# A change to a kernel

A Trainium2 kernel in Tile. Each change is traced through the code before it is run; then its result is given, and at the end why.

## The inputs

From the reference program:

~~~python
D_MODEL = 2048
BATCH = 1
SEQ = 128
DEPTH = 1
DEC_BATCH = 1
DEC_SEQ = 256
PAST_LEN = 128
GRID_W = 64
GLA_HEADS = 4
GLA_DK = 128
GLA_DV = 256
GLA_KEY_WIDTH = GLA_HEADS * GLA_DK
GLA_VAL_WIDTH = GLA_HEADS * GLA_DV
GLA_RANK = 16
GLA_TAU = 16.0
FOURIER_GROUPS = 4
FOURIER_GROUP_DIM = 256
FOURIER_WIDTH = FOURIER_GROUPS * FOURIER_GROUP_DIM
IN_COLS = 2 * GLA_KEY_WIDTH + 2 * GLA_VAL_WIDTH + 2 * GLA_RANK + FOURIER_WIDTH
FFN_HIDDEN = ((8 * D_MODEL + 3 * 256 - 1) // (3 * 256)) * 256
N_MOD = 6
EPS = 1e-6
kernel_name = "hybrid_gla_fnet_diffusion_step"
_drawn_inputs = setup_inputs
def setup_inputs(seed: int = 0) -> dict:
    key = jax.random.key(seed)
    ks = jax.random.split(key, 32)
    f32 = jnp.float32
    nrm = lambda i, shape, s: (jax.random.normal(ks[i], shape, f32) * s)
    gain = lambda i, shape: 1.0 + 0.05 * jax.random.normal(ks[i], shape, f32)
    st_shape = (DEC_BATCH, DEPTH, GLA_HEADS, GLA_DK, GLA_DV)
    return {
        'x_prompt': nrm(0, (BATCH, SEQ, D_MODEL), 1.0),
        'x_sample': nrm(1, (DEC_BATCH, DEC_SEQ, D_MODEL), 1.0),
        'state_gla_fwd': nrm(2, st_shape, 1.0),
        'state_gla_bwd': nrm(3, st_shape, 1.0),
        'c': nrm(4, (DEC_BATCH, D_MODEL), 1.0),
        'c_ctx': nrm(5, (D_MODEL,), 1.0),
        'w_ada': nrm(6, (DEPTH, D_MODEL, N_MOD * D_MODEL), D_MODEL ** -0.5),
        'b_ada': nrm(7, (DEPTH, N_MOD * D_MODEL), 0.02),
        'norm_pre_mix': gain(8, (DEPTH, D_MODEL)),
        'norm_post_mix': gain(9, (DEPTH, D_MODEL)),
        'norm_pre_ffn': gain(10, (DEPTH, D_MODEL)),
        'norm_post_ffn': gain(11, (DEPTH, D_MODEL)),
        'w_in': nrm(12, (DEPTH, D_MODEL, IN_COLS), D_MODEL ** -0.5),
        'w_a2_fwd': nrm(13, (DEPTH, GLA_RANK, GLA_KEY_WIDTH), GLA_RANK ** -0.5),
        'b_a_fwd': nrm(14, (DEPTH, GLA_KEY_WIDTH), 0.1),
        'w_a2_bwd': nrm(15, (DEPTH, GLA_RANK, GLA_KEY_WIDTH), GLA_RANK ** -0.5),
        'b_a_bwd': nrm(16, (DEPTH, GLA_KEY_WIDTH), 0.1),
        'gla_out_norm': gain(17, (DEPTH, GLA_HEADS, GLA_DV)),
        'w_br_gla': nrm(18, (DEPTH, GLA_VAL_WIDTH, D_MODEL), GLA_VAL_WIDTH ** -0.5),
        'w_br_four': nrm(19, (DEPTH, FOURIER_WIDTH, D_MODEL), FOURIER_WIDTH ** -0.5),
        'w_gate': nrm(20, (DEPTH, D_MODEL, 2 * D_MODEL), D_MODEL ** -0.5),
        'b_gate': nrm(21, (DEPTH, 2 * D_MODEL), 0.02),
        'w_out': nrm(22, (DEPTH, D_MODEL, D_MODEL), D_MODEL ** -0.5),
        'w_ffn_gate': nrm(23, (DEPTH, D_MODEL, FFN_HIDDEN), D_MODEL ** -0.5),
        'w_ffn_up': nrm(24, (DEPTH, D_MODEL, FFN_HIDDEN), D_MODEL ** -0.5),
        'w_ffn_down': nrm(25, (DEPTH, FFN_HIDDEN, D_MODEL), FFN_HIDDEN ** -0.5),
    }
def setup_inputs(seed=0):
    import zlib
    import numpy as np
    out = dict(_drawn_inputs(seed))
    spreads = {}
    factors = {'state_gla_fwd': 6.813, 'state_gla_bwd': 6.951, 'gla_out_norm': 3.031, 'b_gate': 8.0}
    for name, (base, spread) in spreads.items():
        noise = np.random.default_rng([zlib.crc32(name.encode()), seed]).standard_normal(out[name].shape)
        drawn = base * np.exp(spread * noise) if base else spread * noise
        out[name] = __import__('jax').numpy.asarray(drawn.astype(out[name].dtype))
    for name, factor in factors.items():
        out[name] = (out[name] * factor).astype(out[name].dtype)
    return out
~~~

## The kernel

This version passes the check below. Parts that the changes do not touch are left out, as marked.

~~~python
import math
from contextlib import ExitStack
import numpy as np
import concourse.bass as bass
import concourse.tile as tile
from concourse import mybir
from concourse._compat import with_exitstack
from concourse.masks import make_identity
F32 = mybir.dt.float32
F32R = mybir.dt.float32r
U32 = mybir.dt.uint32
AF = mybir.ActivationFunctionType
ALU = mybir.AluOpType
PSUM = bass.MemoryType.PSUM
DRAM = bass.MemoryType.DRAM
P = 128
D = 2048
KT = D // P
TC = 128
TL = 256
T = TC + TL
CH = 64
NH = 4
DK = 128
DV = 256
TAU = 16.0
EPS = 1e-6
FF = 5632
FT = FF // P
FC = 4
NFC = FT // FC
# ... lines 32 to 40 stand in the diff
def _constants():
    c = np.zeros((P, NC), np.float32)
    j = np.arange(P)[:, None]
    i = np.arange(P)[None, :]
    same = (j // CH) == (i // CH)
    c[:, 0:128] = (same & (j <= i)) / TAU
# ... lines 47 to 54 stand in the diff
        c[:, C_SELR + 32 * k + k] = 1.0
    ch = np.arange(256)[:, None]
    jj = np.arange(128)[None, :]
    cos = np.cos(2 * np.pi * ((ch * jj) % 256) / 256.0)
    sin = np.sin(2 * np.pi * ((ch * jj) % 256) / 256.0)
    cos2 = cos.copy()
    cos2[:, 0:1] = np.cos(np.pi * ch)
# ... lines 62 to 70 left out
            c[:, base + k * w : base + (k + 1) * w] = m.reshape(kk, P, n).transpose(1, 0, 2).reshape(P, w)
    return c
@with_exitstack
def tile_step(ctx: ExitStack, tc: tile.TileContext, a, o):
    nc = tc.nc
    PE, ACT, DVE, POOL, SP = nc.tensor, nc.scalar, nc.vector, nc.gpsimd, nc.sync
# ... lines 77 to 83 stand in the diff
    spad = const.tile([P, KT, 32], F32, name="spad")
    POOL.memset(spad, 0.0)
    cols = const.tile([P, 6, KT], F32, name="cols_b")
    norms = const.tile([P, 4, KT], F32, name="norms")
    bgate = const.tile([P, 32], F32, name="bgate")
    gnorm = const.tile([P, 8], F32, name="gnorm")
    eps_t = const.tile([P, 1], F32, name="eps_t")
    ones = const.tile([P, P], F32, name="ones")
    POOL.memset(eps_t, EPS)
    POOL.memset(ones, 1.0)
    ident = const.tile([P, P], F32, name="ident")
    make_identity(nc, ident)
    A = {}
    def alloc_A():
        return (
            actp.tile([P, KT, T], F32R, tag="A_hi", name="A_hi"),
            actp.tile([P, KT, T], F32R, tag="A_lo", name="A_lo"),
# ... lines 101 to 107 stand in the diff
        ACT.copy(hi, raw)
        DVE.tensor_sub(lo, raw, hi.bitcast(F32))
        return hi, lo
    def gemm(dst, w, x, kts, n=P, n0=0, k0=0, first=True, last=True):
        for k in range(kts):
            for j, (wi, xi) in enumerate(((0, 0), (0, 1), (1, 0))):
                PE.matmul(
# ... lines 115 to 127 stand in the diff
                nxt[0] += 1
        for gs, body in units:
            body(lambda: ready.pop(0), feed)
    def proj(pool, x, dst):
        def body(take, feed):
            p = pool.tile([P, T], F32, tag="mm", name="pmm")
            for g in range(2):
# ... lines 135 to 149 stand in the diff
        xn = lambda k: xn2[k // 8][:, k % 8, :]
        for q in range(4):
# ... lines 152 to 160 stand in the diff
        ACT.activation(spad[:, :, 0:2], cond, AF.Silu)
# ... lines 162 to 200 stand in the diff
                    op0=ALU.mult, op1=ALU.add,
# ... lines 202 to 229 stand in the diff
        lr = pg.tile([33, T], F32, name="lr")
# ... lines 231 to 236 stand in the diff
                for t in range(3):
                    PE.transpose(kr[:, t, :], kT[:, h, t * P : (t + 1) * P], ident)
                krs = pg.tile([P, 3, P], F32, tag="krs", name="krs")
                ACT.copy(krs, kr)
                yield
                qin, kout, atts, dec, ebs = [], [], [], [], []
                for d in range(2):
                    z = pss.tile([P, 3, P], F32, tag="side", name="z")
                    for t in range(3):
                        c0 = d * 512 + h * P
# ... lines 247 to 258 stand in the diff
                    DVE.tensor_sub(lal, la, lah.bitcast(F32))
                    yield
                    bT = pss.tile([P, T], F32, tag="side", name="bT")
                    for t in range(3):
                        for j, l in enumerate((lah, lal)):
                            PE.matmul(
                                bT[:, t * P : (t + 1) * P], l[:, t, :], tri[:, d * P : (d + 1) * P],
                                start=j == 0, stop=j == 1,
                            )
                    sx = pss.tile([P, 3, P], F32, tag="side", name="sx")
                    for j, l in enumerate((lah, lal)):
# ... lines 270 to 349 stand in the diff
                    yield
            rs = pg.tile([P, 3, 4], F32, name="rs")
            ACT.activation(rs, ss, AF.Sqrt, bias=eps_t[:, 0:1], scale=1.0 / DV)
            DVE.reciprocal(rs, rs)
            for t in range(3):
                for h in range(NH):
                    z = on[:, t, h * DV : (h + 1) * DV]
                    DVE.tensor_scalar_mul(z, z, rs[:, t, h : h + 1])
                yield
        to = lambda dst: proj(psm, hT, dst)
# ... lines 360 to 363 left out
        def gate(i):
            def f(p):
                g = pg.tile([P, T], F32, tag="gz", name="gz", bufs=2)
                ACT.activation(g, p, AF.Identity, bias=bgate[:, i : i + 1])
                SP.dma_start(gates_d[i], g)
            return f
        def gcol(i):
            def f(p):
                g = pg.tile([P, T], F32, tag="gs", name="gs", bufs=2)
                ACT.activation(g, p, AF.Silu)
                g2 = pg.tile([P, T], F32, tag="gs2", name="gs2", bufs=2)
                DVE.tensor_scalar_mul(g2, g, gnorm[:, i : i + 1])
                pt = pss.tile([P, T], F32, tag="side", name="pt")
                for t in range(3):
                    PE.transpose(pt[:, t * P : (t + 1) * P], on[:, t, i * P : (i + 1) * P], ident)
                og = pg.tile([P, T], F32, tag="og", name="og", bufs=2)
                DVE.tensor_mul(og, g2, pt)
                ACT.copy(oT[0][:, i, :], og)
                DVE.tensor_sub(oT[1][:, i, :], og, oT[0][:, i, :].bitcast(F32))
            return f
        win = lambda i: two(a["w_in"], i)
# ... lines 385 to 439 stand in the diff
    )
    with ExitStack() as s:
        pc = s.enter_context(tc.tile_pool(name="pc", bufs=1))
        psm = s.enter_context(tc.tile_pool(name="psmC", bufs=3, space=PSUM))
        pss = s.enter_context(tc.tile_pool(name="pssC", bufs=4, space=PSUM))
        cd = pc.tile([P, NC - C_CSR], F32, name="cd")
        SP.dma_start(cd, a["consts"][:, C_CSR:NC])
# ... lines 447 to 452 left out
                    px = pss.tile([P, 384], F32, tag="side", name="px")
# ... lines 454 to 461 left out
                    pf = pss.tile([P, T], F32, tag="side", name="pf")
# ... lines 463 to 478 left out
            g = pc.tile([P, T], F32, tag="gate", name="gate", bufs=2)
# ... lines 480 to 486 left out
                p = psm.tile([P, T], F32, tag="mm", name="pmm")
# ... lines 488 to 493 left out
        def branch_b(i):
            def body(take, feed):
# ... lines 496 to 499 left out
                p = psm.tile([P, T], F32, tag="mm", name="pmm")
                gemm(p, take(), fT, 8)
                feed()
                y = pc.tile([P, T], F32, tag="yb", name="yb", bufs=2)
                DVE.tensor_mul(y, g, p)
                DVE.tensor_add(y, y, mA[i])
# ... lines 506 to 512 stand in the diff
        ga = lambda i: ([a["w_br_gla"][i]], branch_a(i))
        gb = lambda i: ([a["w_br_four"][i]], branch_b(i))
        df = dft()
        def side():
            while next(df, 1) is None:
                for _ in range(2):
# ... lines 519 to 526 stand in the diff
        rest = []
        for i in range(KT):
            rest.append(gb(i))
            if i + LEAD < KT:
                rest.append(ga(i + LEAD))
        run(rest, ada)
    mT = mg["T"]
    segs = ((0, TC, 0), (TC, T, 1))
# ... lines 535 to 597 stand in the diff
                ACT.activation(sg, p, AF.Silu)
                st["sg"] = sg
            def up_dst(j):
                def dst(p):
                    if "h" not in st:
                        st["h"] = (
# ... lines 604 to 610 stand in the diff
                    DVE.tensor_sub(hl[:, j, :], hf, hh[:, j, :].bitcast(F32))
                return dst
# ... lines 613 to 637 stand in the diff
        sts = [{} for _ in range(NFC)]
        for c in range(NFC + 1):
            if c < NFC:
# ... lines 641 to 661 stand in the diff
    return w.reshape(k // (P * kg), kg, P, m // n, n).transpose(3, 0, 2, 1, 4).reshape(m // n, -1, P, G)
def kernel(**inputs):
    import concourse.bacc as _bacc
    import concourse.tile as _tile
    from concourse import mybir as _mybir
    from concourse.bass_utils import run_bass_kernel_spmd as _run
    x = {k: np.asarray(v) for k, v in inputs.items()}
# ... lines 669 to 686 left out
    a2 = np.zeros((33, 1024), np.float32)
# ... lines 688 to 692 left out
    d["w_gate"] = _tiles(x["w_gate"][0])
    d["w_br_gla"] = _tiles(x["w_br_gla"][0])[:, 0]
    order = np.concatenate([np.arange(128), [128], np.arange(255, 128, -1)])
    order = (np.arange(4)[:, None] * 256 + order[None]).ravel()
    d["w_br_four"] = _tiles(x["w_br_four"][0][order])[:, 0]
    d["w_out"] = _tiles(x["w_out"][0])
    d["w_g"] = _tiles(x["w_ffn_gate"][0])
    d["w_u"] = _tiles(x["w_ffn_up"][0])
# ... lines 701 to 721 left out
~~~

## The check

Each version is built for the chip and then run in the instruction-level simulator with its race detector on. The run must end, and the outputs must be finite and agree with the reference within bounds. A version can fail by a data race, a semaphore race, a deadlock, NaN or inf, wrong values, a read of memory that it has not written, or a refusal by the build. The simulator fills memory that was never written with NaN and refuses most reads of bytes that still belong to an earlier tile. Tile gives a tile its slot at its first write; tiles of one tag take their slots in the order in which the code first writes them, while other ready work may be reordered; a deadlock over slots is found when the kernel is built. The race detector takes semaphore waits and drains, with what follows from them, as order. Queue order serves between TensorE's matmuls and transposes, except in the row-tile case below; on another engine it does not order a compute instruction's write after an earlier compute instruction's read, whatever the distance. It also counts as data races, when nothing orders them, two engines on one PSUM bank and 32-partition quadrant, reads included; two matmuls from different row tiles of one tiling mode into one bank and quadrant; and two Pool instructions in which different Q7 cores both read or both write the same 16 partitions, the cores being counted from each operand's start partition. A wait on an engine's compute instruction covers its earlier compute instructions. Most reads of SBUF or PSUM bytes last written under another tensor's name are refused, padding included.

## Change 1, to the kernel above

~~~diff
--- before.py
+++ after.py
@@ -32,9 +32,9 @@
 G = 1024
 C_TRI = 0
 C_MASK = 512
-C_SELS = 768
-C_SELR = 770
-C_CSR = 834
+C_SELS = 640
+C_SELR = C_SELS + 2
+C_CSR = C_SELR + 64
 C_CT = C_CSR + 768
 C_LT = C_CT + 384
 NC = C_LT + 3 * 512
@@ -47,8 +47,9 @@
     c[:, 128:256] = (same & (j >= i)) / TAU
     c[:, 256:384] = (same & (j > i)) / TAU
     c[:, 384:512] = (same & (j < i)) / TAU
-    c[:, C_MASK : C_MASK + 128] = same & (j <= i)
-    c[:, C_MASK + 128 : C_MASK + 256] = same & (j >= i)
+    jc, ic = j % CH, np.arange(CH)[None, :]
+    c[:, C_MASK : C_MASK + CH] = jc <= ic
+    c[:, C_MASK + CH : C_MASK + 2 * CH] = jc >= ic
     r = np.arange(P)
     for k in range(2):
         c[:, C_SELS + k] = (r % 32) == k
@@ -77,7 +78,7 @@
     ctx.enter_context(nc.allow_non_contiguous_dma(reason="small column loads"))
     const = ctx.enter_context(tc.tile_pool(name="const", bufs=1))
     actp = ctx.enter_context(tc.tile_pool(name="actp", bufs=1))
-    wp = ctx.enter_context(tc.tile_pool(name="wp", bufs=3))
+    wp = ctx.enter_context(tc.tile_pool(name="wp", bufs=4))
     dram = ctx.enter_context(tc.tile_pool(name="dram", bufs=1, space=DRAM))
     cond = const.tile([P, KT, 2], F32, name="cond")
     SP.dma_start(cond, a["cond"])
@@ -101,7 +102,7 @@
         )
     hT = alloc_A()
     def prep(src):
-        raw = wp.tile([P, G], F32, tag="raw", name="raw")
+        raw = wp.tile([P, G], F32, tag="raw", name="raw", bufs=2)
         hi = wp.tile([P, G], F32R, tag="whi", name="whi")
         lo = wp.tile([P, G], F32R, tag="wlo", name="wlo")
         SP.dma_start(raw, src)
@@ -115,13 +116,22 @@
                     dst, w[wi][:, k * n + n0 : k * n + n0 + P], x[xi][:, k0 + k, :],
                     start=first and k == 0 and j == 0, stop=last and k == kts - 1 and j == 2,
                 )
-    AHEAD = 2
-    def run(units, side=None, steps=1):
+    AHEAD = 3
+    def paced(gen, rate):
+        due = 0.0
+        while True:
+            due += rate
+            while due >= 1.0:
+                due -= 1.0
+                if next(gen, 1) is not None:
+                    return
+            yield
+    def run(units, side=None):
         srcs = [g for u in units for g in u[0]]
         ready = [prep(g) for g in srcs[:AHEAD]]
         nxt = [len(ready)]
         def feed():
-            for _ in range(steps if side is not None else 0):
+            if side is not None:
                 next(side, None)
             if nxt[0] < len(srcs):
                 ready.append(prep(srcs[nxt[0]]))
@@ -135,15 +145,43 @@
                 gemm(p, take(), x, 8, k0=8 * g, first=g == 0, last=g == 1)
                 feed()
             dst(p)
+        body.dst = dst
         return body
     def two(w, i):
         return [w[i, 0], w[i, 1]]
+    def add_sq(pool, total, src, first):
+        if first:
+            ACT.activation(total, src, AF.Square)
+            return
+        sq = pool.tile([P, T], F32, tag="sq", name="sq")
+        ACT.activation(sq, src, AF.Square)
+        DVE.tensor_add(total, total, sq)
+    def tok_sum(dst, src):
+        for t in range(3):
+            PE.matmul(dst[:, t : t + 1], src[:, t * P : (t + 1) * P], ones[:, 0:1], start=True, stop=True)
+    def rsqrt(dst, src, scale):
+        ACT.activation(dst, src, AF.Sqrt, bias=eps_t[:, 0:1], scale=scale)
+        DVE.reciprocal(dst, dst)
+    def rows(pool, dst, r):
+        dg = pool.tile([P, T], F32, tag="diag", name="diag", bufs=1)
+        for t in range(3):
+            DVE.tensor_scalar_mul(dg[:, t * P : (t + 1) * P], ident, r[:, t : t + 1])
+        PE.matmul(dst, ones, dg, start=True, stop=True)
+    msx = const.tile([P, 3], F32, name="msx")
     vrow = actp.tile([P, 3, 1024], F32, tag="B_hi", name="vrow")
     mods = const.tile([P, 6, KT, 2], F32, name="mods")
     with ExitStack() as s:
         pa = s.enter_context(tc.tile_pool(name="pa", bufs=1))
         pb = s.enter_context(tc.tile_pool(name="pb", bufs=2))
         ps = s.enter_context(tc.tile_pool(name="psA", bufs=1, space=PSUM))
+        cst = pa.tile([P, 66], F32, name="cstA")
+        SP.dma_start(cst, a["consts"][:, C_SELS : C_SELS + 66])
+        SP.dma_start(cols, a["b_ada"])
+        slabs = {}
+        def load_slab(kb):
+            slabs[kb] = pb.tile([P, KT, 256], F32, tag="slab", name="slab", bufs=3)
+            SP.dma_start(slabs[kb], a["w_ada1"][kb])
+        load_slab(0)
         xn2 = (
             actp.tile([P, 8, T], F32, tag="C_hi", name="xn0"), actp.tile([P, 8, T], F32, tag="C_lo", name="xn1"),
         )
@@ -152,9 +190,6 @@
             SP.dma_start(
                 xn2[q // 2][:, 4 * (q % 2) : 4 * (q % 2) + 4, :], a["xT"][:, 4 * q : 4 * q + 4, :],
             )
-        cst = pa.tile([P, 66], F32, name="cstA")
-        SP.dma_start(cst, a["consts"][:, C_SELS : C_SELS + 66])
-        SP.dma_start(cols, a["b_ada"])
         SP.dma_start(norms, a["norms"])
         SP.dma_start(bgate, a["b_gate"])
         SP.dma_start(gnorm, a["gnorm"])
@@ -162,39 +197,58 @@
         bsc1 = const.tile([P, 2, KT], F32, name="bsc1")
         DVE.tensor_scalar_add(bsc1[:, 0, :], cols[:, 1, :], 1.0)
         DVE.tensor_scalar_add(bsc1[:, 1, :], cols[:, 4, :], 1.0)
-        pada = ps.tile([P, 512], F32, name="pada")
+        pv = [ps.tile([P, 512], F32, name=f"pv{i}") for i in range(6)]
+        pgv = ps.tile([P, 2, 256], F32, name="pgv")
+        pmod = ps.tile([P, 2, 4], F32, name="pmod")
+        qs = pa.tile([P, T], F32, name="qsA")
         for k in range(KT):
-            sq = pb.tile([P, T], F32, tag="sq", name="sq", bufs=2)
-            ACT.activation(sq, xn(k), AF.Square)
-            PE.matmul(pada[:, 0:T], ones, sq, start=k == 0, stop=k == KT - 1)
+            add_sq(pb, qs, xn(k), k == 0)
+        tok_sum(pmod[:, 0, 0:3], qs)
+        DVE.tensor_scalar_mul(msx, pmod[:, 0, 0:3], 1.0 / D)
+        r0 = pa.tile([P, 3], F32, name="r0")
+        rsqrt(r0, msx, 1.0)
+        rows(pb, pv[5][:, 0:T], r0)
         rstd = pa.tile([P, T], F32, name="rstdA")
-        ACT.activation(rstd, pada[:, 0:T], AF.Sqrt, bias=eps_t[:, 0:1], scale=1.0 / D)
-        DVE.reciprocal(rstd, rstd)
-        pv = [ps.tile([P, 512], F32, name=f"pv{i}") for i in range(6)]
-        pmod = ps.tile([P, 512], F32, name="pmod")
+        ACT.copy(rstd, pv[5][:, 0:T])
+        def vprod(kb, w):
+            js = ((0, w[0]), (0, w[1]), (1, w[0]))
+            tg = [(t, g) for t in range(3) for g in range(2)]
+            if kb < KT - 1:
+                order = [(j, t, g) for j in range(3) for t, g in tg]
+            else:
+                order = [(j, t, g) for t, g in tg for j in range(3)]
+            for j, t, g in order:
+                x_, w_ = js[j]
+                PE.matmul(
+                    pv[2 * t + g], hT[x_][:, kb, t * P : (t + 1) * P], w_[:, g * 512 : (g + 1) * 512],
+                    start=kb == 0 and j == 0, stop=kb == KT - 1 and j == 2,
+                )
+        prev = None
         for kb in range(KT):
-            slab = pb.tile([P, KT, 256], F32, tag="slab", name="slab", bufs=3)
-            SP.dma_start(slab, a["w_ada1"][kb])
-            wvh, wvl = prep(a["w_v"][kb])
+            if kb:
+                load_slab(kb)
+            slab = slabs.pop(kb)
+            wv = prep(a["w_v"][kb])
             for k in range(KT):
                 q = 32 * (k % 4)
                 PE.matmul(
-                    pada[q : q + 32, 0:256], spad[:, k, :], slab[:, k, :], start=k < 4, stop=k >= KT - 4,
+                    pgv[q : q + 32, kb % 2, :], spad[:, k, :], slab[:, k, :], start=k < 4, stop=k >= KT - 4,
                 )
             ev = pb.tile([P, 256], F32, tag="ev", name="ev")
-            ACT.copy(ev, pada[:, 0:256])
+            ACT.copy(ev, pgv[:, kb % 2, :])
+            pm = pmod[:, kb % 2, :]
             for m in range(2):
                 PE.matmul(
-                    pmod[:, 2 * m : 2 * m + 2], ev[:, m * P : (m + 1) * P], cst[:, 0:2], start=True, stop=True,
+                    pm[:, 2 * m : 2 * m + 2], ev[:, m * P : (m + 1) * P], cst[:, 0:2], start=True, stop=True,
                 )
-            DVE.tensor_scalar_add(mods[:, 0, kb, :], pmod[:, 0:2], cols[:, 0, kb : kb + 1])
+            DVE.tensor_scalar_add(mods[:, 0, kb, :], pm[:, 0:2], cols[:, 0, kb : kb + 1])
             DVE.tensor_scalar(
-                mods[:, 1, kb, :], pmod[:, 2:4], bsc1[:, 0, kb : kb + 1], norms[:, 0, kb : kb + 1],
+                mods[:, 1, kb, :], pm[:, 2:4], bsc1[:, 0, kb : kb + 1], norms[:, 0, kb : kb + 1],
                 op0=ALU.add, op1=ALU.mult,
             )
-            hx = pb.tile([P, T], F32, tag="hx", name="hx", bufs=2)
+            hx = pb.tile([P, T], F32, tag="hx", name="hx")
             DVE.tensor_mul(hx, xn(kb), rstd)
-            hf = pb.tile([P, T], F32, tag="hf", name="hf", bufs=2)
+            hf = pb.tile([P, T], F32, tag="hf", name="hf")
             for lo, hi, c in ((0, TC, 0), (TC, T, 1)):
                 DVE.tensor_scalar(
                     hf[:, lo:hi], hx[:, lo:hi], mods[:, 1, kb, c : c + 1], mods[:, 0, kb, c : c + 1],
@@ -202,28 +256,66 @@
                 )
             ACT.copy(hT[0][:, kb, :], hf)
             DVE.tensor_sub(hT[1][:, kb, :], hf, hT[0][:, kb, :].bitcast(F32))
-            for j, (x_, w_) in enumerate(((0, wvh), (0, wvl), (1, wvh))):
-                for t in range(3):
-                    for g in range(2):
-                        PE.matmul(
-                            pv[2 * t + g], hT[x_][:, kb, t * P : (t + 1) * P], w_[:, g * 512 : (g + 1) * 512],
-                            start=kb == 0 and j == 0, stop=kb == KT - 1 and j == 2,
-                        )
+            if prev is not None:
+                vprod(kb - 1, prev)
+            prev = wv
+        vprod(KT - 1, prev)
         for t in range(3):
             for g in range(2):
-                ACT.copy(vrow[:, t, g * 512 : (g + 1) * 512], pv[2 * t + g])
+                (DVE.tensor_copy if g else ACT.copy)(vrow[:, t, g * 512 : (g + 1) * 512], pv[2 * t + g])
+    selr = const.tile([P, 64], F32, name="selr")
+    SP.dma_start(selr, a["consts"][:, C_SELR : C_SELR + 64])
+    adap = ctx.enter_context(tc.tile_pool(name="adap", bufs=1))
+    psa = {}
+    def ada_rest(todo):
+        for m in todo:
+            for half in range(2):
+                acc = adap.tile([P, 2, 1024], F32, tag="adacc", name="adacc")
+                for k in range(KT):
+                    w = adap.tile([P, 1024], F32, tag="adaw", name="adaw", bufs=2)
+                    SP.dma_start(w, a["w_ada"][m - 2, half, k])
+                    for c in range(2):
+                        if k == 0:
+                            DVE.tensor_scalar_mul(acc[:, c, :], w, spad[:, k, c : c + 1])
+                        else:
+                            DVE.scalar_tensor_tensor(
+                                acc[:, c, :], w, spad[:, k, c : c + 1], acc[:, c, :], op0=ALU.mult, op1=ALU.add,
+                            )
+                    yield
+                pr = psa["p"].tile([P, 256], F32, tag="side", name="pr")
+                for c in range(2):
+                    for j in range(4):
+                        PE.matmul(
+                            pr[32 * j : 32 * j + 32, :], selr[:, 32 * c : 32 * c + 32],
+                            acc[:, c, j * 256 : (j + 1) * 256], start=c == 0, stop=c == 1,
+                        )
+                ev = adap.tile([P, 256], F32, tag="adev", name="adev")
+                ACT.copy(ev, pr)
+                pt = psa["p"].tile([P, 2, P], F32, tag="side", name="ptm")
+                for b in range(2):
+                    PE.transpose(pt[:, b, :], ev[:, b * P : (b + 1) * P], ident)
+                src = pt.rearrange("p b (j r) -> p j b r", r=32)
+                mh = mods[:, m, 8 * half : 8 * half + 8, :]
+                for c in range(2):
+                    DVE.tensor_copy(mh[:, :, c].rearrange("p (j b) -> p j b", b=2), src[:, :, :, c])
+                bc = lambda v: v[:, 8 * half : 8 * half + 8].unsqueeze(2).to_broadcast([P, 8, 2])
+                DVE.tensor_add(mh, mh, bc(bsc1[:, 1, :] if m == 4 else cols[:, m, :]))
+                w1 = {2: 1, 4: 2, 5: 3}.get(m)
+                if w1 is not None:
+                    DVE.tensor_mul(mh, mh, bc(norms[:, w1, :]))
     gates_d = dram.tile([32, P, T], F32, name="gates_d")
     with ExitStack() as s:
         pg = s.enter_context(tc.tile_pool(name="pg", bufs=1))
         psm = s.enter_context(tc.tile_pool(name="psmB", bufs=3, space=PSUM))
         pss = s.enter_context(tc.tile_pool(name="pssB", bufs=5, space=PSUM))
-        cg = pg.tile([P, 768], F32, name="cg")
+        cgt = actp.tile([P, 8, T], F32, tag="C_lo", name="cg")
+        cg = cgt.rearrange("p a b -> p (a b)")[:, 0:768]
         SP.dma_start(cg, a["consts"][:, 0:768])
         tri = pg.tile([P, 512], F32R, name="tri")
         DVE.tensor_copy(tri, cg[:, 0:512])
-        mask = pg.tile([P, 2, P], U32, name="mask")
-        DVE.tensor_copy(mask, cg[:, 512:768].rearrange("p (a b) -> p a b", a=2))
-        a2 = pg.tile([33, 1024], F32, name="a2")
+        mask = pg.tile([P, 2, CH], U32, name="mask")
+        DVE.tensor_copy(mask, cg[:, C_MASK : C_MASK + 2 * CH].rearrange("p (a b) -> p a b", a=2))
+        a2 = cgt.rearrange("p a b -> p (a b)")[0:33, 768:1792]
         SP.dma_start(a2, a["a2"])
         qk = actp.tile([P, 8, T], F32, tag="B_lo", name="qk")
         qT, kT = qk[:, 0:4, :], qk[:, 4:8, :]
@@ -231,6 +323,10 @@
         POOL.memset(lr[32:33, :], 1.0)
         on = actp.tile([P, 3, 1024], F32, tag="C_hi", name="on")
         ss = pg.tile([P, 3, 4], F32, name="ss")
+        psa["p"] = pss
+        ada = paced(ada_rest((2, 3, 4)), 0.65)
+        def hf(c):
+            return slice(64 * (c % 2), 64 * (c % 2) + 64)
         def gla():
             for h in range(NH):
                 kr = pss.tile([P, 3, P], F32, tag="side", name="kr")
@@ -247,12 +343,11 @@
                         PE.matmul(
                             z[:, t, :], lr[0:33, t * P : (t + 1) * P], a2[0:33, c0 : c0 + P], start=True, stop=True,
                         )
-                    e = pg.tile([P, 3, P], F32, tag="e", name="e")
-                    ACT.activation(e, z, AF.Abs)
-                    ACT.activation(e, e, AF.Exp, scale=-1.0)
-                    ACT.activation(e, e, AF.Ln, bias=1.0)
                     la = pg.tile([P, 3, P], F32, tag="la", name="la")
-                    DVE.scalar_tensor_tensor(la, z, 0.0, e, op0=ALU.min, op1=ALU.subtract)
+                    ACT.activation(la, z, AF.Abs)
+                    ACT.activation(la, la, AF.Exp, scale=-1.0)
+                    ACT.activation(la, la, AF.Ln, bias=1.0)
+                    DVE.scalar_tensor_tensor(la, z, 0.0, la, op0=ALU.min, op1=ALU.subtract)
                     lah = pg.tile([P, 3, P], F32R, tag="lah", name="lah")
                     lal = pg.tile([P, 3, P], F32R, tag="lal", name="lal")
                     ACT.copy(lah, la)
@@ -270,80 +365,75 @@
                         PE.matmul(sx, tri[:, (2 + d) * P : (3 + d) * P], l, start=j == 0, stop=j == 1)
                     eb = pg.tile([P, T], F32, tag=f"eb{d}", name="eb")
                     ACT.activation(eb, bT, AF.Exp)
-                    enb = pg.tile([P, T], F32, tag="enb", name="enb")
-                    ACT.activation(enb, bT, AF.Exp, scale=-1.0)
-                    eo = pg.tile([P, 3, P], F32, tag="eo", name="eo")
-                    ACT.activation(eo, sx, AF.Exp)
+                    ki = pg.tile([P, T], F32, tag="ki", name="ki")
+                    ACT.activation(ki, bT, AF.Exp, scale=-1.0)
+                    ko = pg.tile([P, 3, P], F32, tag=f"ko{d}", name="ko")
+                    ACT.activation(ko, sx, AF.Exp)
                     qi = pg.tile([P, T], F32, tag=f"qi{d}", name="qi")
                     DVE.scalar_tensor_tensor(qi, eb, DK**-0.5, qT[:, h, :], op0=ALU.mult, op1=ALU.mult)
-                    ki = pg.tile([P, T], F32, tag="ki", name="ki")
-                    DVE.tensor_mul(ki, enb, kT[:, h, :])
-                    ko = pg.tile([P, 3, P], F32, tag=f"ko{d}", name="ko")
-                    DVE.tensor_mul(ko, eo, krs)
+                    DVE.tensor_mul(ki, ki, kT[:, h, :])
+                    DVE.tensor_mul(ko, ko, krs)
                     yield
-                    at = pss.tile([P, 3, P], F32, tag="side", name="at")
-                    for t in range(3):
-                        PE.matmul(
-                            at[:, t, :], ki[:, t * P : (t + 1) * P], qi[:, t * P : (t + 1) * P], start=True, stop=True,
-                        )
-                    am = pg.tile([P, 3, P], F32, tag=f"am{d}", name="am")
+                    at = pss.tile([P, 3, CH], F32, tag="side", name="at")
+                    for c in range(6):
+                        cs = slice(c * CH, (c + 1) * CH)
+                        PE.matmul(at[hf(c), c // 2, :], ki[:, cs], qi[:, cs], start=True, stop=True)
+                    am = pg.tile([P, 3, CH], F32, tag=f"am{d}", name="am")
                     POOL.memset(am, 0.0)
-                    DVE.copy_predicated(am, mask[:, d : d + 1, :].to_broadcast([P, 3, P]), at)
+                    DVE.copy_predicated(am, mask[:, d : d + 1, :].to_broadcast([P, 3, CH]), at)
                     ebs.append(eb)
                     qin.append(qi)
                     kout.append(ko)
                     atts.append(am)
                     yield
                 DVE.tensor_add(atts[0], atts[0], atts[1])
-                S = [{}, {}]
+                S = [{0: None}, {1: None}]
                 for d in range(2):
-                    for lat in range(2):
-                        order = list(range(2, 6)) if lat else [0, 1]
-                        if d:
-                            order = order[::-1]
-                        cur = None
-                        if lat:
-                            cur = pg.tile([P, DV], F32, tag=f"S{d}{order[0]}", name="S")
-                            SP.dma_start(cur, a["s0"][d, h])
-                        for i, c in enumerate(order):
-                            S[d][c] = cur
-                            if lat and i == 3:
-                                break
-                            t, half = c // 2, 64 * (c % 2)
-                            dl = pss.tile([P, DV], F32, tag="side", name="dl")
+                    pairs = ((0, 1), (2, 3), (4, 5))
+                    if d:
+                        pairs = ((1, 0), (5, 4), (3, 2))
+                    for n, pair in enumerate(pairs):
+                        t = pair[0] // 2
+                        dl = pss.tile([P, 2, DV], F32, tag="side", name="dl")
+                        used = pair[: 1 if n == 2 else 2]
+                        for i, c in enumerate(used):
                             PE.matmul(
-                                dl, kout[d][half : half + 64, t, :], vrow[half : half + 64, t, h * DV : (h + 1) * DV],
+                                dl[:, i, :], kout[d][hf(c), t, :], vrow[hf(c), t, h * DV : (h + 1) * DV],
                                 start=True, stop=True,
                             )
-                            nm = f"S{d}{order[i + 1]}" if i + 1 < len(order) else f"Sout{d}"
-                            new = pg.tile([P, DV], F32, tag=nm, name="S")
-                            if cur is None:
-                                ACT.copy(new, dl)
+                        if n == 1:
+                            c = pair[0]
+                            S[d][c] = pg.tile([P, DV], F32, tag=f"S{d}{c}", name="S")
+                            SP.dma_start(S[d][c], a["s0"][d, h])
+                        for i, c in enumerate(used):
+                            nxt = pair[1] if i == 0 else pairs[2][0] if n == 1 else "out"
+                            new = pg.tile([P, DV], F32, tag=f"S{d}{nxt}", name="S")
+                            if S[d][c] is None:
+                                ACT.copy(new, dl[:, i, :])
                             else:
                                 e0 = c * CH + (0 if d else CH - 1)
                                 DVE.scalar_tensor_tensor(
-                                    new, cur, ebs[d][:, e0 : e0 + 1], dl, op0=ALU.mult, op1=ALU.add,
+                                    new, S[d][c], ebs[d][:, e0 : e0 + 1], dl[:, i, :], op0=ALU.mult, op1=ALU.add,
                                 )
-                            cur = new
-                            if i % 2 == 1:
-                                yield
-                        if not lat:
-                            SP.dma_start(o["s"][d, h], cur)
+                            S[d][nxt] = new
                         yield
+                    SP.dma_start(o["s"][d, h], S[d]["out"])
                 for t in range(3):
                     po = pss.tile([P, DV], F32, tag="side", name="po")
-                    for c in (2 * t, 2 * t + 1):
-                        half = 64 * (c % 2)
-                        inter = [d for d in range(2) if S[d][c] is not None]
+                    cc = (2 * t, 2 * t + 1)
+                    for c in cc:
                         PE.matmul(
-                            po[half : half + 64, :], atts[0][:, t, half : half + 64], vrow[:, t, h * DV : (h + 1) * DV],
-                            start=True, stop=not inter,
+                            po[hf(c), :], atts[0][hf(c), t, :], vrow[hf(c), t, h * DV : (h + 1) * DV],
+                            start=True, stop=False,
                         )
-                        for n, d in enumerate(inter):
-                            PE.matmul(
-                                po[half : half + 64, :], qin[d][:, c * CH : (c + 1) * CH], S[d][c],
-                                start=False, stop=n == len(inter) - 1,
-                            )
+                    todo = [(d, c) for d in range(2) for c in cc if S[d][c] is not None]
+                    if t == 0:
+                        todo = todo[::-1]
+                    for n, (d, c) in enumerate(todo):
+                        PE.matmul(
+                            po[hf(c), :], qin[d][:, c * CH : (c + 1) * CH], S[d][c],
+                            start=False, stop=n >= len(todo) - 2,
+                        )
                     ACT.copy(on[:, t, h * DV : (h + 1) * DV], po)
                     junk = pg.tile([P, DV], F32, tag="junk", name="junk")
                     ACT.activation(junk, po, AF.Square, accum_out=ss[:, t, h : h + 1])
@@ -385,55 +475,22 @@
         run([(win(24), to(keep_lr))]
             + [(win(4 + i), to(keep(kT, i))) for i in range(4)]
             + [(win(i), to(keep(qT, i))) for i in range(4)])
-        side = gla()
-        run([(two(a["w_gate"], i), to(gate(i))) for i in range(32)], side, steps=2)
-        for _ in side:
+        gl = gla()
+        def side():
+            while True:
+                x = [next(g, 1) for g in (gl, gl, ada)]
+                if x[0] is not None:
+                    break
+                yield
+            yield from ada
+        run([(two(a["w_gate"], i), to(gate(i))) for i in range(32)], side())
+        for _ in gl:
             pass
         oT = (
             actp.tile([P, 8, T], F32R, tag="B_hi", name="o_hi"),
             actp.tile([P, 8, T], F32R, tag="B_lo", name="o_lo"),
         )
-        run([(win(8 + i), to(gcol(i))) for i in range(8)])
-    selr = const.tile([P, 64], F32, name="selr")
-    SP.dma_start(selr, a["consts"][:, C_SELR : C_SELR + 64])
-    adap = ctx.enter_context(tc.tile_pool(name="adap", bufs=1))
-    psa = {}
-    def ada_rest(todo):
-        for m in todo:
-            for half in range(2):
-                acc = adap.tile([P, 2, 1024], F32, tag="adacc", name="adacc")
-                for k in range(KT):
-                    w = adap.tile([P, 1024], F32, tag="adaw", name="adaw", bufs=2)
-                    SP.dma_start(w, a["w_ada"][m - 2, half, k])
-                    for c in range(2):
-                        if k == 0:
-                            DVE.tensor_scalar_mul(acc[:, c, :], w, spad[:, k, c : c + 1])
-                        else:
-                            DVE.scalar_tensor_tensor(
-                                acc[:, c, :], w, spad[:, k, c : c + 1], acc[:, c, :], op0=ALU.mult, op1=ALU.add,
-                            )
-                    yield
-                pr = psa["p"].tile([P, 256], F32, tag="side", name="pr")
-                for c in range(2):
-                    for j in range(4):
-                        PE.matmul(
-                            pr[32 * j : 32 * j + 32, :], selr[:, 32 * c : 32 * c + 32],
-                            acc[:, c, j * 256 : (j + 1) * 256], start=c == 0, stop=c == 1,
-                        )
-                ev = adap.tile([P, 256], F32, tag="adev", name="adev")
-                ACT.copy(ev, pr)
-                pt = psa["p"].tile([P, 2, P], F32, tag="side", name="ptm")
-                for b in range(2):
-                    PE.transpose(pt[:, b, :], ev[:, b * P : (b + 1) * P], ident)
-                src = pt.rearrange("p b (j r) -> p j b r", r=32)
-                mh = mods[:, m, 8 * half : 8 * half + 8, :]
-                for c in range(2):
-                    DVE.tensor_copy(mh[:, :, c].rearrange("p (j b) -> p j b", b=2), src[:, :, :, c])
-                bc = lambda v: v[:, 8 * half : 8 * half + 8].unsqueeze(2).to_broadcast([P, 8, 2])
-                DVE.tensor_add(mh, mh, bc(bsc1[:, 1, :] if m == 4 else cols[:, m, :]))
-                w1 = {2: 1, 4: 2, 5: 3}.get(m)
-                if w1 is not None:
-                    DVE.tensor_mul(mh, mh, bc(norms[:, w1, :]))
+        run([(win(8 + i), to(gcol(i))) for i in range(8)], ada)
     fT = (
         actp.tile([P, 8, T], F32R, tag="C_hi", name="f_hi"),
         actp.tile([P, 8, T], F32R, tag="C_lo", name="f_lo"),
@@ -506,7 +563,6 @@
                 ACT.copy(m[0][:, i, :], y)
                 DVE.tensor_sub(m[1][:, i, :], y, m[0][:, i, :].bitcast(F32))
             return body
-        ada = ada_rest((2, 3, 4, 5))
         foc = lambda i: proj(psm, hT, lambda p: ACT.copy(foT[:, i, :], p))
         run([(two(a["w_in"], 16 + i), foc(i)) for i in range(8)], ada)
         LEAD = 7
@@ -519,8 +575,7 @@
                     next(df, None)
                 next(ada, None)
                 yield
-            while next(ada, 1) is None:
-                yield
+            yield from ada
         run([ga(i) for i in range(LEAD)], side())
         for _ in df:
             pass
@@ -535,63 +590,75 @@
     def halves(t):
         tl = [actp.tile([P, 8, T], F32, tag=f"{t}_{n}", name=f"{t}{n}") for n in ("hi", "lo")]
         return lambda k: tl[k // 8][:, k % 8, :], tl
-    m32, _ = halves("B")
+    mg32, _ = halves("B")
     x1, x1t = halves("C")
     with ExitStack() as s:
-        pd = s.enter_context(tc.tile_pool(name="pd", bufs=2))
+        pe = s.enter_context(tc.tile_pool(name="pe", bufs=2))
         psm = s.enter_context(tc.tile_pool(name="psmD", bufs=3, space=PSUM))
-        pss = s.enter_context(tc.tile_pool(name="pssD", bufs=2, space=PSUM))
+        psd = s.enter_context(tc.tile_pool(name="psd", bufs=2, space=PSUM))
+        pss = s.enter_context(tc.tile_pool(name="pssD", bufs=1, space=PSUM))
+        psr = s.enter_context(tc.tile_pool(name="psr", bufs=2, space=PSUM))
+        psa["p"] = pss
         for q in range(4):
             SP.dma_start(
                 x1t[q // 2][:, 4 * (q % 2) : 4 * (q % 2) + 4, :], a["xT"][:, 4 * q : 4 * q + 4, :],
             )
-        pst = pss.tile([P, T], F32, tag="stat", name="pst", bufs=1)
-        psa["p"] = pss
+        qs = [pe.tile([P, T], F32, tag=f"qs{n}", name="qs", bufs=1) for n in range(3)]
         def wout(i):
             def dst(p):
-                ACT.copy(m32(i), p)
-                sq = pd.tile([P, T], F32, tag="sq", name="sq")
-                ACT.activation(sq, p, AF.Square)
-                PE.matmul(pst, ones, sq, start=i == 0, stop=i == KT - 1)
+                with ExitStack() as hs:
+                    if i >= KT - 2:
+                        hs.enter_context(tc.high_priority(offset=200))
+                    for lo, hi, c in segs:
+                        ACT.mul(mg32(i)[:, lo:hi], p[:, lo:hi], mods[:, 2, i, c : c + 1])
+                    add_sq(pe, qs[0], p, i == 0)
+                    add_sq(pe, qs[2], mg32(i), i == 0)
+                    if i == 0:
+                        DVE.tensor_mul(qs[1], mg32(i), x1(i))
+                    else:
+                        pr = pe.tile([P, T], F32, tag="sg", name="pr")
+                        DVE.tensor_mul(pr, mg32(i), x1(i))
+                        DVE.tensor_add(qs[1], qs[1], pr)
             return dst
-        run([(two(a["w_out"], i), proj(psm, mT, wout(i))) for i in range(KT)], ada, steps=2)
-        r1 = pd.tile([P, T], F32, name="r1")
-        ACT.activation(r1, pst, AF.Sqrt, bias=eps_t[:, 0:1], scale=1.0 / D)
-        DVE.reciprocal(r1, r1)
-        pst2 = pss.tile([P, T], F32, tag="stat2", name="pst2", bufs=1)
-        for k in range(KT):
-            y = pd.tile([P, T], F32, tag="y", name="y")
-            DVE.tensor_mul(y, m32(k), r1)
+        def stats():
+            pst = pss.tile([P, 16], F32, tag="side", name="pst")
+            for n in range(3):
+                tok_sum(pst[:, 4 * n : 4 * n + 3], qs[n])
+            r = pe.tile([P, 2, 3], F32, name="r12", bufs=1)
+            rsqrt(r[:, 0, :], pst[:, 0:3], 1.0 / D)
+            rr = pe.tile([P, 2, T], F32, tag="rr", name="rr", bufs=1)
+            prow = psr.tile([P, T], F32, tag="prow", name="prow")
+            rows(pe, prow, r[:, 0, :])
+            ACT.copy(rr[:, 0, :], prow)
+            u = pe.tile([P, 2, 3], F32, name="u12", bufs=1)
+            DVE.scalar_tensor_tensor(u[:, 0, :], pst[:, 8:11], 0.5, r[:, 0, :], op0=ALU.mult, op1=ALU.mult)
+            DVE.tensor_add(u[:, 0, :], u[:, 0, :], pst[:, 4:7])
+            DVE.scalar_tensor_tensor(u[:, 1, :], u[:, 0, :], 2.0 / D, r[:, 0, :], op0=ALU.mult, op1=ALU.mult)
+            DVE.tensor_add(u[:, 1, :], u[:, 1, :], msx)
+            rsqrt(r[:, 1, :], u[:, 1, :], 1.0)
+            prow = psr.tile([P, T], F32, tag="prow", name="prow")
+            rows(pe, prow, r[:, 1, :])
+            ACT.copy(rr[:, 1, :], prow)
+            return rr
+        def chain(k, rr, h2):
+            t1 = pe.tile([P, T], F32, tag="t1", name="t1", bufs=3)
+            (DVE if k in (0, 5, 10) else POOL).tensor_mul(t1, mg32(k), rr[:, 0, :])
+            DVE.tensor_add(x1(k), t1, x1(k))
+            z = pe.tile([P, T], F32, tag="hf", name="z", bufs=3)
             for lo, hi, c in segs:
                 DVE.scalar_tensor_tensor(
-                    x1(k)[:, lo:hi], y[:, lo:hi], mods[:, 2, k, c : c + 1], x1(k)[:, lo:hi], op0=ALU.mult, op1=ALU.add,
+                    z[:, lo:hi], x1(k)[:, lo:hi], mods[:, 4, k, c : c + 1], rr[:, 1, lo:hi], op0=ALU.mult, op1=ALU.mult,
                 )
-            sq = pd.tile([P, T], F32, tag="sq", name="sq")
-            ACT.activation(sq, x1(k), AF.Square)
-            PE.matmul(pst2, ones, sq, start=k == 0, stop=k == KT - 1)
-        r2 = pd.tile([P, T], F32, name="r2")
-        ACT.activation(r2, pst2, AF.Sqrt, bias=eps_t[:, 0:1], scale=1.0 / D)
-        DVE.reciprocal(r2, r2)
-        h2 = alloc_A()
-        for k in range(KT):
-            y = pd.tile([P, T], F32, tag="y", name="y")
-            DVE.tensor_mul(y, x1(k), r2)
-            hf = pd.tile([P, T], F32, tag="hf", name="hf")
+                ACT.activation(h2[0][:, k, lo:hi], z[:, lo:hi], AF.Identity, bias=mods[:, 3, k, c : c + 1])
             for lo, hi, c in segs:
-                DVE.tensor_scalar(
-                    hf[:, lo:hi], y[:, lo:hi], mods[:, 4, k, c : c + 1], mods[:, 3, k, c : c + 1],
-                    op0=ALU.mult, op1=ALU.add,
+                DVE.scalar_tensor_tensor(
+                    h2[1][:, k, lo:hi], z[:, lo:hi], mods[:, 3, k, c : c + 1], h2[0][:, k, lo:hi].bitcast(F32),
+                    op0=ALU.add, op1=ALU.subtract,
                 )
-            ACT.copy(h2[0][:, k, :], hf)
-            DVE.tensor_sub(h2[1][:, k, :], hf, h2[0][:, k, :].bitcast(F32))
-    with ExitStack() as s:
-        pe = s.enter_context(tc.tile_pool(name="pe", bufs=2))
-        psg = s.enter_context(tc.tile_pool(name="psg", bufs=3, space=PSUM))
-        pss = s.enter_context(tc.tile_pool(name="pssE", bufs=1, space=PSUM))
-        acc, _ = halves("B")
-        psa["p"] = pss
-        pst = pss.tile([P, T], F32, tag="stat", name="pstE")
+        wunits = [(two(a["w_out"], i), proj(psm, mT, wout(i))) for i in range(KT)]
         units = []
+        B = {}
+        h2 = []
         def gu_units(c, st):
             def gate_dst(p):
                 sg = pe.tile([P, T], F32, tag="sg", name="sg")
@@ -604,7 +671,7 @@
                             pe.tile([P, FC, T], F32R, tag="hid_hi", name="hid_hi"),
                             pe.tile([P, FC, T], F32R, tag="hid_lo", name="hid_lo"),
                         )
-                    hf = pe.tile([P, T], F32, tag="hf", name="hfE")
+                    hf = pe.tile([P, T], F32, tag="hf", name="hfE", bufs=3)
                     DVE.tensor_mul(hf, st["sg"], p)
                     hh, hl = st["h"]
                     ACT.copy(hh[:, j, :], hf)
@@ -613,25 +680,32 @@
             out = []
             for j in range(FC):
                 f = c * FC + j
-                out.append((two(a["w_g"], f), proj(psg, h2, gate_dst)))
-                out.append((two(a["w_u"], f), proj(psg, h2, up_dst(j))))
+                out.append((two(a["w_g"], f), proj(psm, h2, gate_dst)))
+                out.append((two(a["w_u"], f), proj(psm, h2, up_dst(j))))
             return out
         def down_units(c, st):
             def body_of(i):
                 def body(take, feed):
                     w = take()
                     for q in range(2):
-                        p = psg.tile([P, T], F32, tag="dn", name="pdn")
+                        p = psd.tile([P, T], F32, tag="dn", name="pdn")
                         gemm(p, w, st["h"], FC, n=2 * P, n0=q * P)
                         k = 2 * i + q
+                        if not B:
+                            B["acc"], _ = halves("B")
+                        acc = B["acc"]
                         if c == 0:
                             ACT.copy(acc(k), p)
+                        elif c < NFC - 1:
+                            DVE.tensor_add(acc(k), acc(k), p)
                         else:
-                            DVE.tensor_add(acc(k), acc(k), p)
-                        if c == NFC - 1:
-                            sq = pe.tile([P, T], F32, tag="sq", name="sqE")
-                            ACT.activation(sq, acc(k), AF.Square)
-                            PE.matmul(pst, ones, sq, start=k == 0, stop=k == KT - 1)
+                            f = pe.tile([P, T], F32, tag="hf", name="ff", bufs=3)
+                            DVE.tensor_add(f, acc(k), p)
+                            if k == 0:
+                                B["qs"] = pe.tile([P, T], F32, tag="qs0", name="qsE", bufs=1)
+                            add_sq(pe, B["qs"], f, k == 0)
+                            for lo, hi, cd in segs:
+                                ACT.mul(acc(k)[:, lo:hi], f[:, lo:hi], mods[:, 5, k, cd : cd + 1])
                     feed()
                 return body
             return [([a["w_d"][c, i]], body_of(i)) for i in range(8)]
@@ -641,21 +715,44 @@
                 units += gu_units(c, sts[c])
             if c > 0:
                 units += down_units(c - 1, sts[c - 1])
-        run(units, ada)
-        for _ in ada:
+        head = units[:3]
+        def first_body(take, feed):
+            with tc.high_priority(offset=150):
+                rr = stats()
+            h2.extend(alloc_A())
+            ps3 = [psm.tile([P, T], F32, tag="mm", name="pmm") for _ in head]
+            for g in range(2):
+                for k in range(8):
+                    chain(8 * g + k, rr, h2)
+                for p in ps3:
+                    gemm(p, take(), h2, 8, k0=8 * g, first=g == 0, last=g == 1)
+                    feed()
+            for p, u in zip(ps3, head):
+                u[1].dst(p)
+        def side():
+            yield from ada
+            yield from paced(ada_rest((5,)), 0.16)
+        sd = side()
+        run(wunits + [([u[0][g] for g in range(2) for u in head], first_body)] + units[3:], sd)
+        for _ in sd:
             pass
-        r3 = pe.tile([P, T], F32, name="r3", bufs=1)
-        ACT.activation(r3, pst, AF.Sqrt, bias=eps_t[:, 0:1], scale=1.0 / D)
-        DVE.reciprocal(r3, r3)
-        for k in range(KT):
-            y = pe.tile([P, T], F32, tag="hf", name="yE")
-            DVE.tensor_mul(y, acc(k), r3)
-            for lo, hi, c in segs:
-                DVE.scalar_tensor_tensor(
-                    x1(k)[:, lo:hi], y[:, lo:hi], mods[:, 5, k, c : c + 1], x1(k)[:, lo:hi], op0=ALU.mult, op1=ALU.add,
-                )
-            if k % 4 == 3:
-                SP.dma_start(o["yT"][:, k - 3 : k + 1, :], x1t[k // 8][:, k % 8 - 3 : k % 8 + 1, :])
+        acc = B["acc"]
+        pst = pss.tile([P, 4], F32, tag="side", name="pstE")
+        tok_sum(pst[:, 0:3], B["qs"])
+        r3 = pe.tile([P, 3], F32, name="r3", bufs=1)
+        rsqrt(r3, pst[:, 0:3], 1.0 / D)
+        prow = psr.tile([P, T], F32, tag="prow", name="prowE")
+        rows(pe, prow, r3)
+        rr = pe.tile([P, T], F32, tag="rr", name="rrE", bufs=1)
+        ACT.copy(rr, prow)
+        for k2 in range(KT // 2):
+            eng, tag = (POOL, "t1") if k2 in (1, 4, 6) else (DVE, "hf")
+            for k in (2 * k2, 2 * k2 + 1):
+                y = pe.tile([P, T], F32, tag=tag, name="yE", bufs=3)
+                eng.tensor_mul(y, acc(k), rr)
+                eng.tensor_add(x1(k), x1(k), y)
+            k = 2 * k2
+            SP.dma_start(o["yT"][:, k : k + 2, :], x1t[k // 8][:, k % 8 : k % 8 + 2, :])
 def _tiles(w, n=P):
     k, m = w.shape
     kg = G // n
~~~

### Trace

1. The diff, hunk by hunk:
 - Constants: `C_SELS` becomes 640, `C_SELR` 642, `C_CSR` 706. The masks shrink to 64 columns each.
 - `wp` goes to bufs=4 with `raw` at 2. `AHEAD` becomes 3, `paced` is new and `run` loses `steps`.
 - Helpers `add_sq`, `tok_sum`, `rsqrt`, `rows` and the tile `msx` are new.
 - Phase A: `pada` becomes `pgv` (two halves) plus a two-half `pmod`. `vprod` runs one slice late.
 - `ada_rest` moves before phase B. `cg` and `a2` move into tag `C_lo`.
 - `gla`: in-place `la`, `ki`, `ko`; `at`/`am` are [P,3,64]; `dl` is one [P,2,256] tile per chunk pair; the `po` order changes.
 - Phase B side work steps `gl` twice and `ada` once. Phase C uses `yield from ada`.
 - Phases D and E merge into pool `pe`, with `stats`, `chain`, `first_body` and Pool multiplies.

2. Constants. The mask occupies columns 512:640, the selectors 640:642 and 642:706. `cst` loads 66 columns from 640 and reads 0:2; `selr` loads 642:706. `cg` covers 0:768, and `mask` takes `cg[:, 512:640]`. `jc <= ic` has shape [128,64], matching the layout of `at`, with keys in their half and 64 queries. `cd` starts at `C_CSR` and has width `NC - C_CSR`; both move together. Closed.

3. SBUF in bytes per partition.
 - Common: A tags 49152, B and C tags 49152, `wp` 8192+32768=40960, `const` about 5216. The sum is 144480.
 - Phase A: slabs 49152, `sq`/`hx`/`hf` 9216, `ev` 2048, `diag` 1536, `qsA` and `rstdA` 3072, `cst` and `r0` about 320. The total is 209824.
 - With `adap` at 17408 the base is 161888.
 - Phase D: `qs` 4608, `sg` 3072, `sq` 3072, `rr` 3072, `diag` 1536, `t1` 4608, `hf` 4608, hidden pair 24576, small tiles about 96. That is 49248, total 211136.
 - The Trainium skill puts usable SBUF at about 208 KiB, 212992 bytes. The tightest phase keeps about 1.8 KiB. It fits by this count.

4. PSUM in phase A: six `pv`, one `pgv` and one `pmod` make eight banks. The `pgv` halves share a bank, but each kb's group ends before the next kb's `start` matmuls, so clearing the bits harms no open sum. `pv[5]` first holds `rows`, is copied to `rstd`, then is overwritten by `vprod(0)` with start at j == 0. Phase D uses 3+2+1+2 = 8 banks. Closed.

5. `cg`/`a2` in `C_lo`. The tag was `xn1`, last read by `DVE.tensor_mul(hx, xn(kb), rstd)` for kb up to 15. `cgt` then writes columns 0:768 and rows 0:33 of 768:1792, and the reads `a2[0:33, c0 : c0 + P]` stay inside that. The next owner, `f_lo`, comes after `for _ in gl`. Closed.

6. `at`: six matmuls, `at[hf(c), c // 2, :]`, with `ki[:, cs]` and `qi[:, cs]` on all 128 contraction rows. They use column halves and one row tile, so queue order serves. `am` is zeroed by Pool and then predicated by DVE at equal shapes. Closed.

7. `dl`. The tile is `pss.tile([P, 2, DV], F32, ...)`: 2 × 256 × 4 = 2048 bytes, exactly one bank. The loop is
 `dl[:, i, :], kout[d][hf(c), t, :], vrow[hf(c), t, h * DV : (h + 1) * DV]`.
 First trip, h=0, d=0, n=0, pair (0,1):
 - i=0, c=0: operands on partitions 0:64, row tile 0, output columns 0:256 of the bank, all four quadrants.
 - i=1, c=1: operands on partitions 64:128, row tile 64, output columns 256:512 of the same bank, all four quadrants.
 Both have K=64 and M=128, so one tiling mode with two row tiles.
 Question: does anything order the pair? The second matmul reads `ko`, written as one tile by `DVE.tensor_mul(ko, ko, krs)`, and `vrow`, complete since phase A. The slot wait for `dl` belongs to the first. No copy or DVE read stands between them, because the state updates form a later loop. So no wait on the first matmul's completion is called for.
 The Trainium skill's PSUM page says different row tiles cannot access one PSUM bank at the same time and that software must order them. The check counts two such matmuls as a race, and queue order is excepted across row tiles. Disjoint columns do not help, since the conflict is by bank and quadrant.
 Middle trip, d=0, n=1, pair (2,3): the same shape. Last trip, n=2: only one chunk, no pair. With d=1, pair (1,0): row tile 64 and then 0, the same conflict.
 The removed code took a fresh `dl` per chunk, so each row tile had its own bank; that separation is gone. This is a data race on every schedule.

8. `po`. The first two matmuls have row tile 0 into `po[0:64]` and row tile 64 into `po[64:128]`: same bank, different quadrants, so no conflict. The following `qin` matmuls use K=128, another tiling mode. For t=0, S[0][0] and S[1][1] are None, so `todo`, reversed for t == 0, is (1,0),(0,1), two entries with one stop each. For t=1 and t=2 it has four entries, and the last two stop, one per half. Closed.

9. `yield from ada` in phase B. `gla` yields 16 per head (1+6+6+3) and 3 more: 67 in all. At two per feed it ends around feed 34; feed 35 breaks into `yield from ada`. There are 32 × 2 = 64 feeds, so the paced steps are 35 + 30 = 65, and 65 × 0.65 gives 42 inner steps of 96. When `run` returns, the temporary `side()` generator is dropped while suspended at `yield from ada`. Python closes a dropped generator and passes the close to its delegate, so `ada` is closed too. Later `next(ada, None)` does nothing. After 42 steps only m=2 is finished, so `mods[:, 3]` and `mods[:, 4]` stay unwritten. `chain` reads `mods[:, 4, k, c : c + 1]`: a read of memory that was not written would follow in phase D. The old `while next(ada, 1) is None: yield` did not delegate. This is a second fault, met later.

10. Phase D Pool work: `POOL.tensor_mul(t1, mg32(k), rr[:, 0, :])` has SBUF operands on the same 128 partitions, so each core stays on its own 16. Its `mg32` reads precede `B["acc"]`, which takes the slots later. Legal.

11. Weighing. The `dl` pair in step 7 is certain and occurs in the first head of phase B, well before the phase D reads of step 9. The space sums and the remaining moves close. The forecast is a failure by a data race: two row tiles writing one PSUM bank and quadrant with nothing between them.

Verdict before the run: it fails with a data race (chance of passing: 4 in 100).

### Result

The version failed with a data race.

~~~text
PsumBankConflict: PSUM bank conflict (core 0): PE WRITE(dl_1891) and the earlier PE WRITE(dl_1891) both use PSUM bank 5, partitions 0-31, and nothing orders them: the earlier instruction is PE instruction #1149 and engine PE is only synchronized with PE instructions through #1132. PSUM collision: two Tensor Engine matmuls from different row tiles (stationary operands at SBUF partitions 0 and 64, tiling mode 64x128) write the same PSUM bank quadrant (partitions 0-127 and 0-127) without ordering. The PE array runs different row tiles of one tiling mode concurrently; on trn2 this is NRT error 1004 (PSUM_COLLISION) at 4 or more fp32 columns per matmul and silently wrong sums at 1-2 columns.
Prior Instruction I-1892 :  PE Matmult out=[dt.float32@dl_1891_set:[[512, 128], [1, 256]]] in=[dt.float32@vrow_86_set:[[3072, 64], [1, 256]], dt.float32@ko_1762_set:[[384, 64], [1, 128]]] start_tensor_calc=True stop_tensor_calc=True tile_size=(64, 128) tile_position=(0, 0) 
Current Instruction I-1893 :  PE Matmult out=[dt.float32@dl_1891_set+256:[[512, 128], [1, 256]]] in=[dt.float32@vrow_86_set+196608:[[3072, 64], [1, 256]], dt.float32@ko_1762_set+24576:[[384, 64], [1, 128]]] start_tensor_calc=True stop_tensor_calc=True tile_size=(64, 128) tile_position=(64, 0)  update:S[PE_49]+=2
~~~

## Trying a fix

Step 7 found this: I-1892 and I-1893 are the c=0 and c=1 matmuls, row tiles 0 and 64, filling columns 0:256 and 256:512 of `dl_1891`, bank 5. Each chunk needs its own bank. Step 9's dropped `yield from ada`, in phase B, also needs mending.

~~~diff
--- before.py
+++ after.py
@@ -395,9 +395,9 @@
                     for n, pair in enumerate(pairs):
                         t = pair[0] // 2
-                        dl = pss.tile([P, 2, DV], F32, tag="side", name="dl")
                         used = pair[: 1 if n == 2 else 2]
+                        dl = [pss.tile([P, DV], F32, tag="side", name="dl") for _ in used]
                         for i, c in enumerate(used):
                             PE.matmul(
-                                dl[:, i, :], kout[d][hf(c), t, :], vrow[hf(c), t, h * DV : (h + 1) * DV],
+                                dl[i], kout[d][hf(c), t, :], vrow[hf(c), t, h * DV : (h + 1) * DV],
                                 start=True, stop=True,
                             )
@@ -410,9 +410,9 @@
                             new = pg.tile([P, DV], F32, tag=f"S{d}{nxt}", name="S")
                             if S[d][c] is None:
-                                ACT.copy(new, dl[:, i, :])
+                                ACT.copy(new, dl[i])
                             else:
                                 e0 = c * CH + (0 if d else CH - 1)
                                 DVE.scalar_tensor_tensor(
-                                    new, S[d][c], ebs[d][:, e0 : e0 + 1], dl[:, i, :], op0=ALU.mult, op1=ALU.add,
+                                    new, S[d][c], ebs[d][:, e0 : e0 + 1], dl[i], op0=ALU.mult, op1=ALU.add,
                                 )
                             S[d][nxt] = new
@@ -483,5 +483,6 @@
                     break
                 yield
-            yield from ada
+            while next(ada, 1) is None:
+                yield
         run([(two(a["w_gate"], i), to(gate(i))) for i in range(32)], side())
         for _ in gl:
@@ -576,5 +577,6 @@
                 next(ada, None)
                 yield
-            yield from ada
+            while next(ada, 1) is None:
+                yield
         run([ga(i) for i in range(LEAD)], side())
         for _ in df:
~~~

Two live `dl` tiles hold two of the five `side` banks, so the row tiles meet in no bank; `psmB` plus `pssB` stay at eight. `ada` now survives both runs. It needs 97 inner calls, 150 paced steps at 0.65; about 129 likely precede phase D, whose 32 `wout` feeds finish it before `chain` reads `mods[:, 4]`. The left-out feed counts and phase D, not yet reached by a run, are the remaining risk. Chance of passing: 84 in 100.

The patched version passed the check.

The run confirms that the patched version passes the check; it was not run on a chip. The patch cures the bank conflict and keeps the rest of the change, giving up the shared `dl` bank: a pair holds two `side` slots. "Each chunk needs its own bank" is too strong, since a wait would serve. Step 9 shows the closed generator for phase B only. Phase C's hunk, which rests on left-out `dft` lines, and phase B's were not tested alone.

## Why change 1 failed

The rule that decides is in the check and in the Trainium skill's PSUM page: different row tiles of one tiling mode may not write one bank and quadrant unordered, and disjoint columns do not help. Before the change, a fresh `dl` per chunk protected these lines.

The second fault, found by reading and not shown by a run, has a Python rule: closing a generator suspended at `yield from ada` closes `ada` too, while one suspended in a loop over `next(ada, 1)` leaves it open.

A chip would be harmed: 256 columns exceeds the 4 at which that page and the message give error 1004.

The trace in hindsight. The forecast of the trace was right, and for the real cause: the message confirms both row tiles and the missing wait of step 7. Recounted and holding: step 3's totals 209824 and 211136, step 8's two and four `todo` entries, and step 9's 67 yields, 65 paced steps and 42 inner steps of 96. Step 9's second fault, `ada` closed with `mods[:, 3]` and `mods[:, 4]` unwritten, was never run alone: the first run stopped before phase D, and the patched version replaces the line with `while next(ada, 1) is None:`. Its pass shows that the SBUF and PSUM tiles of steps 3 and 4 fit and that the Pool work of step 10 is accepted by this check; it does not show the byte sums themselves, nor how step 9's fault would have appeared.

To carry over. When a change packs outputs of matmuls with K below 128 into one PSUM tile, compare the start partitions of their stationary operands: different row tiles of one tiling mode need separate banks or quadrants, or a wait or an explicit drain between them, even where the columns are disjoint.
